# A change to a kernel

A Trainium2 kernel in raw Bass. Each change is traced through the code before it is run; then its result is given, and at the end why.

## The inputs

From the reference program:

~~~python
D_MODEL = 2048
BATCH = 1
SEQ = 256
DEPTH = 1
CHUNK = 64
MLSTM_HEADS = 8
MLSTM_WIDTH = D_MODEL
MLSTM_HEAD_DIM = MLSTM_WIDTH // MLSTM_HEADS
QK_CONV_WIDTH = 4
POOL_GROUPS = 4
POOL_WIDTH = D_MODEL // 2
POOL_GROUP_DIM = POOL_WIDTH // POOL_GROUPS
POOL_WINDOWS = (2, 4, 8, 16)
RMS_EPS = 1e-6
IN_SPLITS = (MLSTM_WIDTH, MLSTM_WIDTH, MLSTM_WIDTH, MLSTM_WIDTH, MLSTM_WIDTH,
             MLSTM_HEADS, MLSTM_HEADS, POOL_WIDTH, POOL_WIDTH, D_MODEL, D_MODEL)
IN_WIDTH = 5 * MLSTM_WIDTH + 2 * MLSTM_HEADS + 2 * POOL_WIDTH + 2 * D_MODEL
N_META = 16
D_MIX = D_MODEL
Q_BLOCK = 128
ROPE_THETA = 10000.0
A_HEADS = 8
A_QK_DIM = 64
A_V_DIM = 2 * A_QK_DIM
A_WIDTH = A_HEADS * A_V_DIM
B_HEADS = 8
B_Q_LORA = 512
B_KV_LORA = 256
B_NOPE = 128
B_ROPE = 64
B_V_DIM = 128
B_WIDTH = B_HEADS * B_V_DIM
A_Q_COLS = A_HEADS * 2 * A_QK_DIM
A_K_COLS = A_HEADS * 2 * A_QK_DIM
A_V_COLS = A_WIDTH
A_G_COLS = A_WIDTH
B_CQ_COLS = B_Q_LORA
B_CKV_COLS = B_KV_LORA
def setup_inputs(seed=0):
    out = dict(first_inputs(seed))
    for name, value in second_inputs(seed + 1).items():
        if name != "x":
            out[name + "_2"] = value
    return out
def setup_inputs(seed=0):
    import zlib
    import numpy as np
    out = dict(_drawn_inputs(seed))
    spreads = {}
    factors = {'mlstm_i_bias': 64.0,
     'qk_conv_b': 8.0,
     'mlstm_norm_w': 2.725,
     'attn_norm_w_2': 6.274,
     'diff_lambda_2': 2.871,
     'diff_subln_w_2': 32.357,
     'mla_q_norm_w_2': 8.0,
     'mla_kv_norm_w_2': 8.0,
     'final_norm_w_2': 8.195}
    for name, (base, spread) in spreads.items():
        noise = np.random.default_rng([zlib.crc32(name.encode()), seed]).standard_normal(out[name].shape)
        drawn = base * np.exp(spread * noise) if base else spread * noise
        out[name] = jnp.asarray(drawn.astype(out[name].dtype))
    for name, factor in factors.items():
        out[name] = (out[name] * factor).astype(out[name].dtype)
    return out
~~~

## The kernel

This version passes the check below. Parts that the changes do not touch are left out, as marked.

~~~python
import math
import numpy as np
import concourse.bass as bass
from concourse import mybir
F32 = mybir.dt.float32
F32R = mybir.dt.float32r
ACT = mybir.ActivationFunctionType
ALU = mybir.AluOpType
AX = mybir.AxisListType
P = 128
D = 2048
S = 256
META = 16
L2 = S + META
KC = D // P
TOK = S // P
H = 8
HD = D // H
VW = HD + 1
EPS = 1e-6
LAM0 = 0.8 - 0.6 * math.exp(-0.3 * 0)
MLA_SCALE = (128 + 64) ** -0.5
COLS = 512
SLOT_KC = 2
SLOT = SLOT_KC * COLS
RING = 4
LEAD = 3
GROUP = KC // SLOT_KC
STAGES = (
    ("QK", ("qk", "qk"), 4),
    ("V", ("v", "v"), 2),
    ("OZ", ("o", "z"), 4),
    ("UZ", ("u", "zb"), 2),
    ("MG", ("ga", "pa", "gb", "pb"), 4),
    ("WO", ("wo", "wo"), 2),
    ("CKQ", ("cq", "ckv"), 1),
    ("AK", ("ak", "ak"), 1),
    ("AV", ("av", "av"), 1),
    ("AQ", ("aq", "aq"), 1),
    ("UQ", ("uq", "uq", "ur"), 1),
    ("UKV", ("uk", "uk", "uv", "uv"), 1),
    ("G", ("g",), 4),
    ("W2", ("w2", "w2"), 2),
)
N_SLOTS = {"pb": 4, "uq": 2, "ur": 2, "uk": 1, "uv": 1}
def slots_of(kind):
    return N_SLOTS.get(kind, GROUP)
def first_slots():
    at, out = 0, {}
    for name, kinds, times in STAGES:
        out[name] = at
        at += times * sum(map(slots_of, kinds))
    return out, at
FIRST, SLOTS = first_slots()
GATE_W = 32 + H
SLOT_W = 1088
BY_FEATURE, BY_TOKEN, SECOND, SECOND_KEYS = (48, 512), (0, 512), (0, 528), (16, 528)
LAYOUT_OF = {"v": BY_TOKEN, "wo": BY_TOKEN, "uv": BY_TOKEN, "w2": BY_TOKEN, "cq": SECOND_KEYS, "ckv": SECOND_KEYS,
             "ak": SECOND_KEYS, "av": SECOND_KEYS, "aq": SECOND, "g": SECOND}
def slot_layouts():
    out = []
    for name, kinds, times in STAGES:
        of = [LAYOUT_OF.get(kind, BY_FEATURE) for kind in kinds for _ in range(slots_of(kind))] * times
        if name in ("V", "WO"):
            of[:LEAD] = out[-LEAD:]
        out += of
    return out
LAYOUTS = slot_layouts()
OUT_ORDER = (0, 2, 1, 3)
HIGH_AT = (("g", 0), ("g", 7), ("w2", 1), ("w2", 3))
LOW_AT = (("g", 1), ("w2", 0), ("w2", 2), ("w2", 4))
def slot_turn(n, r):
    return n // RING if isinstance(n, int) else (n - r) // RING
def align(n):
    return n + -n % 32
def packed(parts):
    at, out = 0, {}
    for name, n in parts:
        out[name] = (at, at + n)
        at += n
    return out, at
SMALL, SMALL_W = packed((
    ("norm_pre", 16), ("conv_w", 128), ("conv_b", 32), ("mnorm", 16), ("pscale", 8), ("attn_norm", 16),
    ("qnorm", 4), ("kvnorm", 2), ("subln", 1), ("ibias", 1), ("fbias", 1), ("lambda", 256), ("half", 4), ("ident", 128)))
K0 = 144
KEYS = K0 + L2
CONST, CONST_W = packed((
    ("ones", 128), ("dmask", 384), ("inv", 64), ("rel", KEYS),
    ("slope", 8), ("cos", L2), ("sin", L2), ("rot", 128)))
def build_program(nc, ctx, x, meta, w_stream, w_gates, pool_w, small_in, const_in, post_w, final_w, out):
    x1_dram = nc.dram_tensor("x1_kept", (P, TOK, D), F32, kind="Internal").ap()
    BASE = 16512
    R_X, R_C, R_Y, R_Z, R_V, R_T = 51200, 86016, 118784, 151552, 167936, 184384
    KB4 = 4096
    def sb(name, shape, dt, offset):
        return nc.alloc_sbuf_tensor_at(name, shape, dt, offset=BASE + offset)
    raw = [sb(f"raw{r}", [P, SLOT_KC, COLS], F32, r * KB4) for r in range(RING)]
    wh_at = [sb(f"wh{r}", [P, SLOT_W], F32R, RING * KB4 + r * 4 * SLOT_W) for r in range(RING)]
    wl_at = [sb(f"wl{r}", [P, SLOT_W], F32R, RING * KB4 + (RING + r) * 4 * SLOT_W) for r in range(RING)]
    def slot_view(slot, layout):
        first, pitch = layout
        return slot[:, first:first + SLOT_KC * pitch].rearrange("p (c n) -> p c n", n=pitch)[:, :, 0:COLS]
    xh = sb("xh", [P, KC, S], F32R, R_X)
    xl = sb("xl", [P, KC, S], F32R, R_X + 16384)
    qk = sb("qk", [P, 2 * KC, S], F32, R_C)
    yh = sb("yh", [P, KC, S], F32R, R_Y)
    yl = sb("yl", [P, KC, S], F32R, R_Y + 16384)
    xn = sb("xn", [P, TOK, D], F32, R_Y)
    xsq = sb("xsq", [P, TOK, D], F32, R_C)
    zh = sb("zh", [P, KC // 2, S], F32R, R_Z)
    zl = sb("zl", [P, KC // 2, S], F32R, R_Z + 8192)
    vn = sb("vn", [P, TOK, H * VW], F32, R_V)
    kst = sb("kst", [P, 2, S], F32, R_Z)
    darg = sb("darg", [P, 384], F32, R_Z + 2048)
    dmat = sb("dmat", [P, 384], F32, R_Z + 3584)
    pt = sb("pt", [P, 384], F32, R_Z + 5120)
    hn = sb("hn", [P, TOK, HD], F32, R_Z + 6656)
    mrow = sb("mrow", [H, S], F32, R_Z + 8704)
    rows = sb("rows", [H, 6, S], F32, R_Z + 9728)
    wg = sb("wg", [P, KC, GATE_W], F32, R_Z)
    wgh = sb("wgh", [P, KC, GATE_W], F32R, R_Z + 4 * KC * GATE_W)
    wgl = sb("wgl", [P, KC, GATE_W], F32R, R_Z + 8 * KC * GATE_W)
    mh = sb("mh", [P, KC, S], F32R, R_C)
    ml = sb("ml", [P, KC, S], F32R, R_C + 16384)
    upad = sb("upad", [P, 4, META + S], F32, R_C)
    wa = sb("wa", [P, 4, META + S], F32, R_C + 4352)
    wb = sb("wb", [P, 4, META + S], F32, R_C + 8704)
    pooled = sb("pooled", [P, 4, S], F32, R_C + 13056)
    poolw = sb("poolw", [P, 8, HD], F32, R_C + 17152)
    work = [sb(f"work{b}", [P, 4, S], F32, R_T + b * 4352) for b in range(4)]
    T2 = R_T + 4 * 4352
    small = sb("small", [P, SMALL_W], F32, T2)
    T3 = T2 + align(4 * SMALL_W)
    const = sb("const", [P, CONST_W], F32, T3)
    T4 = T3 + align(4 * CONST_W)
    cqn = sb("cqn", [P, TOK, COLS], F32, R_T)
    sqs = sb("sqs", [P, COLS], F32, R_T + 4352)
    sqk = sb("sqk", [P, 2, L2], F32, R_T + 4352)
    diagk = sb("diagk", [P, L2], F32, R_T + 2 * 4352)
    stat = sb("stat", [P, 144], F32, T4)
    x2h = sb("x2h", [P, KC, L2], F32R, R_X)
    x2l = sb("x2l", [P, KC, L2], F32R, R_X + 17408)
    metan = sb("metan", [META, D], F32, R_V)
    metasq = sb("metasq", [META, D], F32, R_T)
    metat = sb("metat", [P, KC, META], F32, R_V + 8192)
    aq = sb("aq", [P, H, S], F32, R_C)
    ak = sb("ak", [P, H, L2], F32, R_C + 8192)
    kn = sb("kn", [P, H, L2], F32, R_C + 16896)
    qp = sb("qp", [P, H // 2, S], F32, R_C + 25600)
    qst = [sb(f"qst{b}", [P, S], F32, R_C + 29696 + 1024 * b) for b in range(3)]
    kpe = sb("kpe", [P, L2], F32, T4 + 576)
    qhalf = [qst[0], small[:, slice(*SMALL["lambda"])]]
    avn = sb("avn", [P, 3, H * P], F32, R_Y)
    vbn = sb("vbn", [P, 3, H * P], F32, R_Y + 12288)
    qn = sb("qn", [P, H, S], F32, R_Y + 24576)
    ckvf = sb("ckvf", [P, 3, L2], F32, R_Z)
    avt = sb("avt", [P, H, L2], F32, R_Z + 4608)
    gates = sb("gates", [P, KC, S], F32, R_Z)
    cqh = sb("cqh", [P, 4, S], F32R, R_V)
    cql = sb("cql", [P, 4, S], F32R, R_V + 4096)
    KVP = 3 * P
    ckh = sb("ckh", [P, 2, KVP], F32R, R_V + 8192)
    ckl = sb("ckl", [P, 2, KVP], F32R, R_V + 8192 + 3072)
    oall = sb("oall", [P, KC, S], F32, R_V)
    W1, W2_, W3 = R_T + 4352, R_T + 2 * 4352, R_T + 3 * 4352
    sbd = sb("sbd", [P, 2, KEYS], F32, W1)
    ond = sb("ond", [P, TOK, P], F32, W1 + 3328)
    wmix = sb("wmix", [P, KEYS], F32, W2_)
    wt = sb("wt", [P, 384], F32, W2_ + 1664)
    wts = sb("wts", [META, S], F32, W2_ + 3200)
    pm = [sb(f"pm{b}", [P, KEYS], F32, W3 + 1664 * b) for b in range(2)]
    onm = sb("onm", [P, TOK, P], F32, W3 + 3328)
    oh = sb("oh", [P, KC, S], F32R, R_V)
    ol = sb("ol", [P, KC, S], F32R, R_Z)
    yn = sb("yn", [P, TOK, D], F32, R_C)
    finalw = sb("finalw", [P, D], F32, R_C + 16384)
    x1r = sb("x1r", [P, TOK, D], F32, R_Y)
    ps = nc.alloc_psum_tensor("ps", [P, 8, 512], F32)
    def sm(name, a=0, n=None):
        lo, hi = SMALL[name]
        return small[:, lo + a:lo + a + (n or hi - lo - a)]
    def cn(name, a=0, n=None, p=P):
        lo, hi = CONST[name]
        return const[0:p, lo + a:lo + a + (n or hi - lo - a)]
    ident = sm("ident")
    def spread(ap, n):
        return ap.unsqueeze(2).to_broadcast([ap.shape[0], ap.shape[1], n])
    on = sb("on", [P, TOK, D], F32, R_Z)
    postw = sb("postw", [P, D], F32, R_X)
    xr = sb("xr", [P, TOK, D], F32, R_Y)
    sems = {}
    def sem(name):
        if name not in sems:
            sems[name] = ctx.enter_context(nc.semaphore(name))
        return sems[name]
    raw_in = [sem(f"raw_in{r}") for r in range(RING)]
    wh_done = sem("wh_done")
    split_done = sem("split_done")
    slots_done = sem("slots_done")
    s_tile = sem("first_tile_summed")
    psum_free = [sem("psum_free0"), sem("psum_free1")]
    def wait(eng, s, v):
        if not isinstance(v, int) or v > 0:
            eng.wait_ge(s, v)
    def group_numbers():
        at, outp = 0, {}
        for name, kinds, times in STAGES:
            outp[name] = at
            at += times * len(kinds)
        return outp
    FIRST_G = group_numbers()
    def pe_group(pe, n, frees, out_at, moving, tiles, tokens, ring=0, kcs=KC, cols=COLS, before=None,
                 chunk=lambda kc: kc, first_tile_early=False, like=None):
        hi, lo = moving
        steps = [(k, range(len(tiles)) if tiles else [0]) for k in range(kcs // SLOT_KC)]
        if first_tile_early:
            steps = steps[:-RING] + [(k, [m]) for m in range(len(tiles)) for k, _ in steps[-RING:]]
        for k, turn_of in steps:
            if turn_of[0] == 0:
                if before:
                    before(k)
                wait(pe, split_done, n + k + 1)
            r = (ring + k) % RING
            layout = LAYOUTS[(n if like is None else like) + k]
            whr, wlr = slot_view(wh_at[r], layout), slot_view(wl_at[r], layout)
            def free(c, at):
                if k == 0 and c == 0:
                    for s, v, o in frees:
                        if o == at:
                            wait(pe, s, v)
            for c in range(SLOT_KC):
                kc = k * SLOT_KC + c
                a, z = kc == 0, kc == kcs - 1
                kc = chunk(kc)
                if tiles:
                    for m in turn_of:
                        o, t = out_at(m), tiles[m]
                        free(c, m)
                        pe.matmul(o, hi[:, kc, t], whr[:, c, 0:cols], start=a, stop=False)
                        pe.matmul(o, hi[:, kc, t], wlr[:, c, 0:cols], start=False, stop=False)
                        last = pe.matmul(o, lo[:, kc, t], whr[:, c, 0:cols], start=False, stop=z)
                else:
                    two = tokens.stop - tokens.start <= S
                    for j in range(cols // P):
                        f = slice(j * P, (j + 1) * P)
                        st = a and (j % 2 == 0 or not two)
                        free(c, j)
                        pe.matmul(out_at(j), whr[:, c, f], hi[:, kc, tokens], start=st, stop=False,
                                  skip_group_check=True)
                        pe.matmul(out_at(j), whr[:, c, f], lo[:, kc, tokens], start=False, stop=False,
                                  skip_group_check=True)
                        last = pe.matmul(out_at(j), wlr[:, c, f], hi[:, kc, tokens], start=False, stop=z,
                                         skip_group_check=True)
            if not tiles or turn_of[-1] == len(tiles) - 1:
                last.then_inc(slots_done, 1)
            elif k == kcs // SLOT_KC - 1:
                last.then_inc(s_tile, 1)
    def half_bank(parity):
        return lambda j: ps[:, 2 * parity + j // 2, (j % 2) * S:(j % 2) * S + S]
    def whole_bank(first, width=COLS):
        return lambda m: ps[:, first + m, 0:width]
    def banks(parity):
        return ps[:, 2 * parity:2 * parity + 2, :].rearrange("p b (j s) -> p (b j) s", j=2)
    s_x, s_small, s_const, s_wg = [sem("x_in0"), sem("x_in1")], sem("small_in"), sem("const_in"), sem("wg_in")
    s_x_squares, s_x_mean, s_rstd, s_x_normed = sem("x_squares"), sem("x_mean"), sem("x_rstd"), sem("x_normed")
    s_x_turned, s_x_high, s_x_low = sem("x_turned"), sem("x_high"), sem("x_low")
    s_wgh, s_wgl, s_gate_sums, s_gate_rows = sem("gate_w_high"), sem("gate_w_low"), sem("gate_sums"), sem("gate_rows")
    s_gate_log, s_gate_scanned, s_gate_bound, s_gate_turned, s_gate_columns = (sem("gate_log"), sem("gate_scanned"), sem("gate_bound"),
                                          sem("gate_turned"), sem("gate_columns"))
    s_conv_first, s_conv, s_conv_sigmoid, s_qk = sem("conv_first"), sem("conv_done"), sem("conv_sigmoid"), sem("qk_done")
    s_head_keys, s_head_scores, s_head_exponent, s_head_decay, s_head_weights, s_head_sums = (sem("head_keys"), sem("head_scores"), sem("head_exponent"),
                                             sem("head_decay"), sem("head_weights"), sem("head_sums"))
    s_head_denominator, s_head_squares, s_head_mean, s_head_rstd, s_head_normed, s_head_turned, s_head_kept = (sem("head_denominator"), sem("head_squares"), sem("head_mean"),
                                                     sem("head_rstd"), sem("head_normed"), sem("head_turned"),
                                                     sem("head_kept"))
    s_z_sigmoid, s_y = sem("z_sigmoid"), sem("y_done")
    s_u_kept, s_pool, s_pool_mixed, s_pool_w_in, s_zb_sigmoid, s_yb_done = (sem("u_kept"), sem("pooled"), sem("pool_mixed"), sem("pool_w_in"),
                                             sem("zb_sigmoid"), sem("yb_done"))
    s_ga, s_gb, s_merged = sem("ga_sigmoid"), sem("gb_sigmoid"), sem("merged")
    s_out_squares, s_post, s_x_again = sem("out_squares"), sem("post_w_in"), sem("x_again")
    s_out_mean, s_out_rstd, s_x1 = sem("out_mean"), sem("out_rstd"), sem("x1_done")
    s_out = sem("stored")
    s_meta, s_meta_squares, s_meta_mean, s_meta_rstd, s_meta_normed, s_meta_turned, s_meta_kept = (sem("meta_in"), sem("meta_squares"), sem("meta_mean"),
                                                      sem("meta_rstd"), sem("meta_normed"), sem("meta_turned"),
                                                      sem("meta_kept"))
    s_xkept, s_x1_squares, s_x1_mean, s_x1_rstd, s_x1_normed, s_x2_turned, s_x2_high, s_x2_low = (
        sem("x1_kept"), sem("x1_squares"), sem("x1_mean"), sem("x1_rstd"), sem("x1_normed"), sem("x2_turned"),
        sem("x2_high"), sem("x2_low"))
    s_cks, s_cksum, s_ckm, s_ckr, s_ckd, s_ckb, s_krm, s_ckl, s_kpe = (
        sem("ckv_squares"), sem("ckv_sums"), sem("ckv_mean"), sem("ckv_rstd"), sem("ckv_diagonal"),
        sem("ckv_spread"), sem("kr_rotated"), sem("ckv_low"), sem("kpe_done"))
    s_cqs, s_cqm, s_cqr, s_cqn, s_cqt, s_cql = (sem("cq_squares"), sem("cq_mean"), sem("cq_rstd"),
                                                sem("cq_normed"), sem("cq_turned"), sem("cq_low"))
    s_avt, s_avm, s_avn = sem("av_kept"), sem("av_turned"), sem("av_done")
    s_qpr, s_qpm, s_qp, s_l1, s_l2, s_lam = (sem("qp_raw"), sem("qp_rotated"), sem("qp_done"), sem("lambda_sums"), sem("lambda_exp"),
                                                   sem("lambda_done"))
    s_gsum, s_gs, s_gate = sem("gate_summed"), sem("gate_sigmoid"), sem("gate_done")
    pair = {name: sem("pair_" + name) for name in (
        "queries", "scores_d", "scores_m", "max_d", "exp_d", "mix", "max_m", "exp_m", "turned_d", "kept_d",
        "sums_d", "squares", "mean", "rstd", "scale", "normed_d", "back_d", "out_d", "turned_m", "kept_m",
        "sums_m", "inverse_m", "normed_m", "back_m", "out_m")}
    s_out_gated, s_out_high, s_out_low, s_final_w_in, s_x1_back, s_y_summed, s_y_squares, s_y_mean, s_y_rstd, s_y_scaled = (
        sem("out_gated"), sem("out_high"), sem("out_low"), sem("final_w_in"), sem("x1_back"), sem("y_summed"),
        sem("y_squares"), sem("y_mean"), sem("y_rstd"), sem("y_scaled"))
    s_one, s_pad = sem("vn_ones"), sem("pad_zeroed")
    block = ctx.enter_context(nc.Block())
    @block.sync
    def _(sp):
        sp.dma_start(xn[:, 0, :], x[0:P, :]).then_inc(s_x[0], 16)
        sp.dma_start(small[:, :], small_in).then_inc(s_small, 16)
        sp.dma_start(xn[:, 1, :], x[P:S, :]).then_inc(s_x[1], 16)
        for n in range(RING):
            sp.dma_start(raw[n][:, :, :], w_stream[n]).then_inc(raw_in[n], 16)
        sp.dma_start(wg[:, :, :], w_gates).then_inc(s_wg, 16)
        sp.dma_start(const[:, :], const_in).then_inc(s_const, 16)
        with sp.Fori(1, SLOTS // RING) as i:
            for r in range(RING):
                sp.wait_ge(split_done, i * RING + (r - RING + 1))
                sp.dma_start(raw[r][:, :, :], w_stream[bass.ds(i * RING + r, 1), :, :, :].rearrange(
                    "o p c n -> p (o c) n")).then_inc(raw_in[r], 16)
        for n in range(SLOTS - SLOTS % RING, SLOTS):
            sp.wait_ge(split_done, n - RING + 1)
            sp.dma_start(raw[n % RING][:, :, :], w_stream[n]).then_inc(raw_in[n % RING], 16)
        for c in range(4):
            m, q = c // 2, c % 2
            sp.wait_ge(s_y_scaled, c + 1)
            sp.dma_start(out[m * P:(m + 1) * P, q * 1024:(q + 1) * 1024], yn[:, m, q * 1024:(q + 1) * 1024]).then_inc(
                s_out, 16)
        sp.wait_ge(s_xkept, 16)
        sp.wait_ge(s_out, 4 * 16)
    @block.tensor
    def _(pe):
        def turn(o, i, n=P):
            return pe.transpose(o, i, ident[0:n, 0:n])
        def by_feature(rows_, made, s, parts):
            for m, b in parts:
                pe.wait_ge(made, 2 * m + b // 2 + 1)
                for c in range(4 * b, 4 * b + 4):
                    last = turn(ps[:, c // 2, (c % 2) * S + m * P:(c % 2) * S + (m + 1) * P],
                                rows_[:, m, c * P:(c + 1) * P])
                if m == TOK - 1:
                    last.then_inc(s, 1)
        last_block = [(m, 3) for m in range(TOK)]
        by_feature(xn, s_x_normed, s_x_turned, [(m, b) for m in range(TOK) for b in range(3)])
        def groups(name, i, moving, token_kinds=(), before=None):
            kinds = dict((a, b) for a, b, _ in STAGES)[name]
            per = sum(map(slots_of, kinds))
            off = 0
            in_loop = not isinstance(i, int)
            one = 1 if in_loop else i
            for j, kind in enumerate(kinds):
                by_token = kind in token_kinds
                pe_group(pe, FIRST[name] + i * per + off,
                         [(psum_free[j % 2], FIRST_G[name] // 2 + i * (len(kinds) // 2) + j // 2, 0)],
                         whole_bank(2 * (j % 2)) if by_token else half_bank(j % 2), moving[kind],
                         [slice(m * P, (m + 1) * P) for m in range(TOK)] if by_token else None, slice(0, S),
                         kcs=slots_of(kind) * SLOT_KC, like=FIRST[name] + one * per + off,
                         first_tile_early=name == "WO" and not in_loop and (i, j) == (1, 1), before=before and (lambda k, j=j, kind=kind: before(j, kind, k)))
                off += slots_of(kind)
        X, Y, Z = (xh, xl), (yh, yl), (zh, zl)
        def x_there(j, kind, k):
            if j == 0 and k == 1:
                by_feature(xn, s_x_normed, s_x_turned, last_block)
            pe.wait_ge(s_x_low, (k * SLOT_KC + SLOT_KC - 1) // 4 + 1)
        groups("QK", 0, {"qk": X}, before=x_there)
        with pe.Fori(1, 4) as i:
            groups("QK", i, {"qk": X})
        pe.wait_ge(s_wgl, 1)
        for kc in range(KC):
            o = ps[0:GATE_W, 4, 0:S]
            pe.matmul(o, wgh[:, kc, :], xh[:, kc, :], start=kc == 0, stop=False)
            pe.matmul(o, wgl[:, kc, :], xh[:, kc, :], start=False, stop=False)
            last = pe.matmul(o, wgh[:, kc, :], xl[:, kc, :], start=False, stop=kc == KC - 1)
# ... lines 374 to 411 left out
        def mix(i, j, k):
            if j == 1 and k == 6:
                pe.wait_ge(s_pool, i + 1)
                pe.wait_ge(s_pool_w_in, 16)
                wait(pe, s_yb_done, i)
                for jj in range(4):
                    for cc in range(2):
                        g = jj // 2
                        last = pe.matmul(ps[:, 4 + g, (jj % 2) * S:(jj % 2) * S + S],
                                         poolw[:, (2 * i + g) * 2 + cc, (jj % 2) * P:(jj % 2) * P + P],
                                         pooled[:, 2 * g + cc, :], start=cc == 0, stop=cc == 1)
                last.then_inc(s_pool_mixed, 1)
        for i in range(2):
            groups("UZ", i, {"u": X, "zb": X}, before=lambda j, kind, k: mix(i, j, k))
        def projected(j, kind, k):
            if kind == "pa" and k == 0:
                pe.wait_ge(s_y, 4)
            if kind == "pb" and k == 0:
                pe.wait_ge(s_yb_done, 2)
        with pe.Fori(0, 4) as i:
            groups("MG", i, {"ga": X, "pa": Y, "gb": X, "pb": Z}, before=projected)
        def merged_there(i, j, k):
            pe.wait_ge(s_merged, (k * SLOT_KC + SLOT_KC - 1) // 4 + 1)
            if i == 1 and j == 0 and k == 2:
                pe.wait_ge(s_meta_normed, 1)
                for c in range(KC):
                    last = turn(ps[:, 6, c * META:(c + 1) * META], metan[:, c * P:(c + 1) * P], META)
                last.then_inc(s_meta_turned, 1)
# ... lines 440 to 450 left out
        def x2_there(k):
            if k == 1:
                by_feature(on, s_x1_normed, s_x2_turned, last_block)
            pe.wait_ge(s_x2_low, (k * SLOT_KC + SLOT_KC - 1) // 4 + 1)
        def both():
            return [(psum_free[0], uses[0], 0), (psum_free[1], uses[1], 2)]
        def used(*parities):
            for parity in parities:
                uses[parity] += 1
# ... lines 460 to 540 left out
        def turned(w, s):
            for at, lo in ((0, 0), (P, K0), (2 * P, K0 + P)):
                turn(ps[:, 5, at:at + P], w[:, lo:lo + P])
            for at, lo in ((0, P), (P, K0 + 2 * P)):
                last = turn(ps[0:META, 6, at:at + P], w[:, lo:lo + META])
            last.then_inc(s, 1)
        def weighted(bank, v, h, s):
            hc = bass.ds(h * P, P)
            pe.matmul(ps[:, bank, 0:P], wt[:, 0:P], v[:, 0, hc], start=True, stop=False)
            pe.matmul(ps[:, bank, 0:P], wts[:, 0:P], v[0:META, 1, hc], start=False, stop=True)
            pe.matmul(ps[:, bank, P:2 * P], wt[:, P:2 * P], v[:, 0, hc], start=True, stop=False)
            pe.matmul(ps[:, bank, P:2 * P], wt[:, 2 * P:3 * P], v[:, 1, hc], start=False, stop=False)
            pe.matmul(ps[:, bank, P:2 * P], wts[:, P:2 * P], v[0:META, 2, hc], start=False, stop=True).then_inc(s, 1)
        def back(bank, o, s):
            for m in range(TOK):
                last = turn(ps[:, bank, m * P:(m + 1) * P], o[:, m, :])
            last.then_inc(s, 1)
# ... lines 558 to 587 left out
        def gate_group(q):
            pe_group(pe, FIRST["G"] + q * GROUP, [(s_gsum, q, 0)] if not isinstance(q, int) or q else [],
                     half_bank(0), X2, None, slice(META, L2), ring=FIRST["G"] % RING, like=FIRST["G"] + GROUP,
                     before=lambda k: quarter(q * 2 + k // 4, k % 4, k // 4))
# ... lines 592 to 597 left out
        for j in range(4):
            def out_there(k):
                if j == 0:
                    if k < 2:
                        quarter(H, k, 0)
                    pe.wait_ge(s_out_low, k // 2 + 1)
            pe_group(pe, FIRST["W2"] + j * GROUP, [(s_y_summed, 2 * (j - 1), 0)] if j >= 2 else [(s_gsum, 4, 0) if j else (pair["max_m"], H, 0)],
                     whole_bank(2 * (1 - j % 2)), (oh, ol), [slice(0, P), slice(P, S)], None,
                     ring=FIRST["W2"] % RING, before=out_there, first_tile_early=j == 3, chunk=lambda kc: OUT_ORDER[kc // 4] * 4 + kc % 4)
    def run(eng, split, evac, attend, attend_late, breaks):
# ... lines 608 to 646 left out
    def _(act):
        def drain():
            act.drain()
        def split(n, r, layout):
            act.wait_ge(raw_in[r], 16 * slot_turn(n, r) + 16)
            wait(act, slots_done, n - RING + 1)
            act.activation(slot_view(wh_at[r], layout), raw[r][:, :, :], ACT.Copy).then_inc(wh_done, 1)
# ... lines 654 to 658 left out
        def high_parts(hi, b, name, s):
            for j in range(4):
                c = 4 * b + j
                last = act.activation(hi[:, c, :], ps[:, c // 2, (c % 2) * S:(c % 2) * S + S], ACT.Copy,
                                      scale=sm(name, c, 1))
            last.then_inc(s, 1)
# ... lines 665 to 669 left out
        def out_squares(q, m):
            act.activation(ps[:, 4 + m, :], ps[:, 2 * (q % 2) + m, :], ACT.Square,
                           accum_out=stat[:, 12 + 4 * m + q:13 + 4 * m + q])
            act.drain()
        def y_squares(q, m):
            act.wait_ge(s_y_summed, 2 * q + m + 1)
            act.activation(sqs[:, :], yn[:, m, q * COLS:(q + 1) * COLS], ACT.Square,
                           accum_out=stat[:, 12 + 4 * m + q:13 + 4 * m + q])
            act.drain().then_inc(s_y_squares, 1)
# ... lines 679 to 782 left out
        def exps(parts, p, s):
            for x_, bias, total, scale in parts:
                act.activation(x_, x_, ACT.Exp, bias=bias, scale=scale, accum_out=total)
            act.drain().then_inc(s, 1)
# ... lines 787 to 790 left out
            def keep(s, t):
                act.wait_ge(t, p + 1)
                act.activation(wt[:, :], ps[:, 5, 0:384], ACT.Copy)
                act.activation(wts[:, :], ps[0:META, 6, 0:S], ACT.Copy)
                act.drain().then_inc(s, 1)
# ... lines 796 to 875 left out
            def x1_squares(c):
                m, q = c // 2, slice(c % 2 * 1024, c % 2 * 1024 + 1024)
                act.wait_ge(s_x1, c + 1)
                act.activation(work[0][:, :, :].rearrange("p a s -> p (a s)"), xr[:, m, q], ACT.Square,
                               scale=D ** -0.5, accum_out=stat[:, 44 + c:45 + c])
                act.drain().then_inc(s_x1_squares, 1)
# ... lines 882 to 898 left out
        def attend_late(kind, k, i, j):
            if kind == "g":
                quarter(i * 2 + k // 4, k % 4, k // 4, True)
            if kind == "w2" and i == 0 and j == 0 and k < 2:
                quarter(H, k, 0, True)
            if kind == "g" and isinstance(i, int) and i == 3 or kind == "w2" and i == 0 and j == 0:
                for turn, b in enumerate(OUT_ORDER):
                    if (kind, k) == HIGH_AT[turn]:
                        act.wait_ge(s_out_gated, turn + 1)
                        act.activation(oh[:, 4 * b:4 * b + 4, :], gates[:, 4 * b:4 * b + 4, :], ACT.Copy).then_inc(
                            s_out_high, 1)
        run(act, split, evac, attend, attend_late, {"CKQ": between})
# ... lines 911 to 913 left out
    def _(dve):
        tt, ts, stt = dve.tensor_tensor, dve.tensor_scalar, dve.scalar_tensor_tensor
        def drain():
            dve.drain()
        def split(n, r, layout):
            dve.wait_ge(wh_done, n + 1)
            tt(slot_view(wl_at[r], layout), raw[r][:, :, :], slot_view(wh_at[r], layout).bitcast(F32),
               ALU.subtract).then_inc(split_done, 1)
# ... lines 922 to 928 left out
        def low_parts(lo, hi, b, name, s):
            for j in range(4):
                c = 4 * b + j
                last = stt(out=lo[:, c, :], in0=ps[:, c // 2, (c % 2) * S:(c % 2) * S + S], scalar=sm(name, c, 1),
                           in1=hi[:, c, :].bitcast(F32), op0=ALU.mult, op1=ALU.subtract)
            last.then_inc(s, 1)
# ... lines 935 to 939 left out
        def split_high_low(hi, lo, src, s):
            dve.tensor_copy(hi, src)
            drain()
            tt(lo, src, hi.bitcast(F32), ALU.subtract).then_inc(s, 1)
        def y_sum(q, m):
            c = slice(q * COLS, (q + 1) * COLS)
            tt(yn[:, m, c], ps[:, 2 * (1 - q % 2) + m, :], x1r[:, m, c], ALU.add).then_inc(s_y_summed, 1)
# ... lines 947 to 1126 left out
        def attend(kind, k, i, j):
# ... lines 1128 to 1206 left out
            if kind == "g" and isinstance(i, int) and i == 3 or kind == "w2" and i == 0 and j == 0:
                for turn, b in enumerate(OUT_ORDER):
                    if (kind, k) == LOW_AT[turn]:
                        c = slice(4 * b, 4 * b + 4)
                        dve.wait_ge(s_out_high, turn + 1)
                        tt(ol[:, c, :], gates[:, c, :], oh[:, c, :].bitcast(F32), ALU.subtract).then_inc(s_out_low, 1)
            if kind == "qk" and isinstance(i, int) and j == 0 and k == 5:
                dve.wait_ge(s_wgh, 1)
# ... lines 1215 to 1274 left out
        def row_mean(m, s):
            dve.tensor_reduce(stat[:, 20 + m:21 + m], stat[:, 12 + 4 * m:16 + 4 * m], AX.X, ALU.add)
            drain()
            ts(stat[:, 20 + m:21 + m], stat[:, 20 + m:21 + m], 1.0 / D, EPS, ALU.mult, ALU.add).then_inc(s, 1)
        def between():
            c3 = slice(3 * COLS, D)
            def mean(m):
                dve.wait_ge(s_out_squares, 4 + m)
                row_mean(m, s_out_mean)
                tt(on[:, m, c3], ps[:, 2 + m, :], postw[:, c3], ALU.mult)
                if m == 1:
                    dve.drain().then_inc(psum_free[1], 1)
                else:
                    drain()
            def x1_rows(m):
                dve.wait_ge(s_out_rstd, m + 1)
                for q in (slice(0, D // 2), slice(D // 2, D)):
                    stt(out=xr[:, m, q], in0=on[:, m, q], scalar=stat[:, 22 + m:23 + m], in1=xr[:, m, q],
                        op0=ALU.mult, op1=ALU.add).then_inc(s_x1, 1)
            def x1_scale(m):
                dve.wait_ge(s_x1_squares, 2 * m + 2)
                ts(stat[:, 26 + m:27 + m], stat[:, 44 + 2 * m:45 + 2 * m], stat[:, 45 + 2 * m:46 + 2 * m], EPS,
                   ALU.add, ALU.add).then_inc(s_x1_mean, 1)
                dve.wait_ge(s_x1_rstd, m + 1)
                for q in (slice(0, D // 2), slice(D // 2, D)):
                    ts(on[:, m, q], xr[:, m, q], stat[:, 28 + m:29 + m], None, ALU.mult).then_inc(s_x1_normed, 1)
# ... lines 1301 to 1317 left out
        def attend_late(kind, k, i, j):
            if kind == "g":
                quarter(i * 2 + k // 4, k % 4, k // 4, True)
            if kind == "w2" and i == 0 and j == 0 and k < 2:
                quarter(H, k, 0, True)
            if kind == "g" and isinstance(i, int) and i == 3 or kind == "w2" and i == 0 and j == 0:
                for turn, b in enumerate(OUT_ORDER):
                    c = slice(4 * b, 4 * b + 4)
                    if (kind, k) == HIGH_AT[turn]:
                        drain()
                        tt(gates[:, c, :], gates[:, c, :], oall[:, c, :], ALU.mult).then_inc(s_out_gated, 1)
# ... lines 1329 to 1350 left out
        def set_down(h):
            e = small[0:H, bass.ds(SMALL["ident"][0] + h, 1)]
            pool.tensor_tensor(mrow[:, :], rows[:, 0, :], e.to_broadcast([H, S]), ALU.mult).then_inc(s_head_keys, 1)
            pool.tensor_copy(kst[:, :, :], qk[:, bass.ds(h * 2 + KC, 2), :]).then_inc(s_head_keys, 1)
        def rstd(h):
            pool.wait_ge(s_head_mean, h + 1)
            pool.tensor_tensor(stat[:, 8:10], stat[:, 6:8], half, ALU.pow).then_inc(s_head_rstd, 1)
# ... lines 1358 to 1388 left out
        def set_queries(p):
            pool.tensor_copy(qst[1][:, :], qn[:, bass.ds(p, 1), :].rearrange("p o s -> p (o s)")).then_inc(
                pair["queries"], 1)
            pool.drain()
            for b in range(2):
                r = slice(64 * b, 64 * b + 64)
                pool.tensor_copy(qhalf[b][r, :], aq[r, bass.ds(p, 1), :].rearrange("p o s -> p (o s)")).then_inc(
                    pair["queries"], 1)
            pool.drain()
        def set_rotated(t):
            pool.tensor_copy(qst[2][:, :], qp[:, bass.ds(t, 1), :].rearrange("p o s -> p (o s)")).then_inc(
                pair["queries"], 1)
        def pair_rstd(p, odd):
            b = 64 + 40 * odd
            pool.wait_ge(pair["mean"], p + 1)
            pool.tensor_tensor(stat[:, b + 22:b + 24], stat[:, b + 20:b + 22], half, ALU.pow).then_inc(pair["rstd"], 1)
# ... lines 1405 to 1431 left out
def small_array(v):
    a = np.zeros((P, SMALL_W), np.float32)
    def put(name, m):
        lo, hi = SMALL[name]
        a[:m.shape[0], lo:hi] = m
# ... lines 1437 to 1449 left out
    put("lambda", np.tile(v["diff_lambda_2"].reshape(1, 256), (P, 1)))
    return a
def gates_array(w):
    a = np.zeros((P, KC, GATE_W), np.float32)
    w = w.reshape(KC, P, 2 * H).transpose(1, 0, 2)
    a[:, :, 0:H], a[:, :, 32:GATE_W] = w[:, :, 0:H], w[:, :, H:]
    return a
def const_array():
    a = np.zeros((P, CONST_W), np.float32)
    def put(name, m):
        lo, hi = CONST[name]
        a[:m.shape[0], lo:hi] = m
# ... lines 1462 to 1467 left out
    put("inv", np.tile(inv, (P, 1)))
# ... lines 1469 to 1472 left out
    put("slope", np.tile(slopes, (P, 1)))
# ... lines 1474 to 1476 left out
    put("cos", np.tile(np.cos(ang), (4, 1)))
    put("sin", np.tile(np.sin(ang), (4, 1)))
# ... lines 1479 to 1486 left out
    def groups(w):
        k, n = w.shape
        return w.reshape(k // (SLOT_KC * P), SLOT_KC, P, n // COLS, COLS).transpose(3, 0, 2, 1, 4)
# ... lines 1490 to 1513 left out
def kernel(**v):
# ... lines 1515 to 1519 left out
    arrays = {
# ... lines 1521 to 1527 left out
        "post_w": np.tile(v["norm_post_w"].reshape(1, D), (P, 1)),
        "final_w": np.tile(v["final_norm_w_2"].reshape(1, D), (P, 1)),
    }
    nc = bacc.Bacc("TRN2", target_bir_lowering=False, num_devices=1)
    args = [nc.dram_tensor(f"in_{name}", a.shape, mybir.dt.from_np(a.dtype), kind="ExternalInput").ap()
            for name, a in arrays.items()]
    out = nc.dram_tensor("out", (S, D), F32, kind="ExternalOutput").ap()
# ... lines 1535 to 1539 left out
~~~

## The check

Each version is built for the chip and then run in the instruction-level simulator with its race detector on. The run must end, and the outputs must be finite and agree with the reference within bounds. A version can fail by a data race, a semaphore race, a deadlock, NaN or inf, wrong values, a read of memory that it has not written, or a refusal by the build. The simulator fills memory that was never written with NaN and refuses most reads of bytes that still belong to an earlier tile.

## Change 1, to the kernel above

~~~diff
--- before.py
+++ after.py
@@ -54,7 +54,7 @@
 FIRST, SLOTS = first_slots()
 GATE_W = 32 + H
 SLOT_W = 1088
-BY_FEATURE, BY_TOKEN, SECOND, SECOND_KEYS = (48, 512), (0, 512), (0, 528), (16, 528)
+BY_FEATURE, BY_TOKEN, SECOND, SECOND_KEYS = (16, 512), (0, 512), (0, 528), (16, 528)
 LAYOUT_OF = {"v": BY_TOKEN, "wo": BY_TOKEN, "uv": BY_TOKEN, "w2": BY_TOKEN, "cq": SECOND_KEYS, "ckv": SECOND_KEYS,
              "ak": SECOND_KEYS, "av": SECOND_KEYS, "aq": SECOND, "g": SECOND}
 def slot_layouts():
@@ -170,7 +170,7 @@
     wts = sb("wts", [META, S], F32, W2_ + 3200)
     pm = [sb(f"pm{b}", [P, KEYS], F32, W3 + 1664 * b) for b in range(2)]
     onm = sb("onm", [P, TOK, P], F32, W3 + 3328)
-    oh = sb("oh", [P, KC, S], F32R, R_V)
+    oh = sb("oh", [P, KC, S + 1], F32R, R_V)[:, :, 0:S]
     ol = sb("ol", [P, KC, S], F32R, R_Z)
     yn = sb("yn", [P, TOK, D], F32, R_C)
     finalw = sb("finalw", [P, D], F32, R_C + 16384)
~~~

### Trace

1. The diff, hunk by hunk.
 - Hunk 1: `BY_FEATURE` goes from `(48, 512)` to `(16, 512)`. It touches the column start inside `wh_at[r]` and `wl_at[r]` for kinds using that layout.
 - Hunk 2: `oh` at `R_V` becomes `[P, KC, S + 1]` sliced to `[:, :, 0:S]`. Chunk pitch goes from 1024 to 1028 bytes. No semaphore changes.

2. Hunk 1, bounds. `slot_view` takes `first:first + 2*512`, so columns 16 to 1040 of `SLOT_W` 1088. `SECOND_KEYS` still ends at 16 + 1056 = 1072. Everything is inside the slot.

3. Hunk 1, agreement of writer and reader. Could a writer use one start and the PE another? ACT writes `slot_view(wh_at[r], layout)`, DVE writes `slot_view(wl_at[r], layout)`, and the PE reads with `LAYOUTS[...]`. All come from the same tuple. `LAYOUTS` is built by kind name, and the `of[:LEAD] = out[-LEAD:]` copy at V and WO carries the new tuple along. For slot 0 the start is 16 on both sides; for a V slot after `LEAD` it is 0 on both.

4. Hunk 1, reuse. A slot is rewritten after `wait(act, slots_done, n - RING + 1)`: slot 4 waits for 1, slot 40 for 37. The count covers the whole slot whatever its columns. DVE follows `wh_done`. The new start opens no unordered overlap, and a start at byte 64 is aligned to fp32.

5. Hunk 2, size. 16 * 257 * 4 = 16448 bytes. `R_V` 167936 + 16448 = 184384 = `R_T`, so the tensor ends exactly where `work[0]` and `cqn` begin. `vn` had the same size (2 * 8 * 257 * 4 = 16448). The last element used ends at 15 * 1028 + 1024 = 16444. No spill.

6. Hunk 2, operand legality. `oh[:, 4*b:4*b+4, :]` has steps of 257 and 1 elements within a partition; dim 0 is still the tensor's row. Each chunk starts at a multiple of 4 bytes, which meets the element-alignment rule of the Trainium skill's SBUF page. PE, ACT and DVE all index the same view, so the values of `oh` are placed consistently.

7. Hunk 2, aliasing. `oall = sb("oall", [P, KC, S], F32, R_V)` sits under `oh`, with pitch 1024. Before the change chunk c of each covered the same bytes. Is each `oh` block now still written only over consumed `oall` bytes? The order is `OUT_ORDER = (0, 2, 1, 3)`:
 - Turn 0, b = 0: `oh` chunks 0 to 3 cover bytes 0 to 3*1028 + 1024 = 4108. `oall` chunks 0 to 3 end at 4096. Bytes 4096 to 4108 are `oall[:, 4, 0:3]`.
 - Turn 1, b = 2: `oh` chunks 8 to 11 cover 8224 to 12332. `oall` chunk 12 starts at 12288, so 44 bytes, `oall[:, 12, 0:11]`, are hit.
 - Turn 2, b = 1: 4112 to 8220; it reaches 28 bytes of `oall` chunk 8, consumed at turn 1.
 - Turn 3, b = 3: 12336 to 16444, nothing pending.

8. When are those bytes read? DVE gates with `tt(gates[:, c, :], gates[:, c, :], oall[:, c, :], ALU.mult)`. `HIGH_AT` places turn 0 at ("g", 0), turn 1 at ("g", 7), turn 2 (chunks 4 to 7) at ("w2", 1), turn 3 (chunks 12 to 15) at ("w2", 3). ACT writes `oh` for turn 0 after `s_out_gated` reaches 1, and DVE waits `s_out_high` 1 at `LOW_AT` ("g", 1), long before gating chunk 4. So `oall[:, 4, 0:3]` holds `oh[:, 3, 253:256]` when it is multiplied. Likewise `oall[:, 12, 0:11]` holds the end of `oh` chunk 11, with `s_out_high` 2 waited at ("w2", 0).

9. Does something write chunk 4 or 12 after the `oh` write and repair it? The writers of `oall` lie in left-out parts of `quarter`. If they came later they would instead overwrite the tail of `oh` chunks 3 and 11, which the PE still reads in W2. Either order leaves wrong data.

10. Would it be reported as a race? The write at turn 0 and the read at turn 2 are joined by `s_out_high`; turn 1 and turn 3 likewise. The gating has `drain()` before it, and ACT follows `s_out_gated`. From the printed lines the accesses are ordered. The bytes are finite and were written, so neither NaN nor an unwritten read follows.

11. Size of the error. Tokens 0 to 2 get 128 foreign features of 2048, and tokens 0 to 10 another 128. These go through `w2` into whole rows of `yn`, and the row mean too. An error of about a quarter of the attention part in rows 0 to 2 is far above rounding of a split fp32 product, though the residual dilutes it.

12. Weighing. Hunk 1 is harmless. Hunk 2 fits to the byte but shifts `oh` over unread `oall` chunks 4 and 12 on every schedule. The forecast is finite, wrong values; an unseen ordering edge for `oall` leaves a small chance of a race report first.

Verdict before the run: it gives wrong values (chance of passing: 4 in 100).

### Result

The version read memory that it had not written, or went out of bounds.

~~~text
RuntimeError: Attempt to read data for sbuf tensor oall_122 (id: 79) accessed memory that's potentially conflicting with
  - oh_131 (line 96, 
~~~

## Trying a fix

Steps 7 and 8 found the overlap; the message, cut after `oh_131 (line 96, `, names it as a refused `oall_122` read. Line 96, the `return` of `sb`, belongs to the `oh` entry. Both tensors need one pitch, so `oall` takes `S + 1` too.

~~~diff
--- before.py
+++ after.py
@@ -162,5 +162,5 @@
     ckh = sb("ckh", [P, 2, KVP], F32R, R_V + 8192)
     ckl = sb("ckl", [P, 2, KVP], F32R, R_V + 8192 + 3072)
-    oall = sb("oall", [P, KC, S], F32, R_V)
+    oall = sb("oall", [P, KC, S + 1], F32, R_V)[:, :, 0:S]
     W1, W2_, W3 = R_T + 4352, R_T + 2 * 4352, R_T + 3 * 4352
     sbd = sb("sbd", [P, 2, KEYS], F32, W1)
~~~

Chunk c of both tensors now starts at 1028 * c, so each `oh` block lands only on `oall` chunks already multiplied into `gates`. The padded `oall` also ends exactly at `R_T`. Left-out writers of `oall` likely index single chunks and should accept the view; one that flattens several chunks would be refused. The printed `w_stream` load indexes a view with `bass.ds` and merges a size-one dimension, which makes that risk modest. Chance of passing: 87 in 100.

The patched version passed the check.

The run confirms that a common pitch of `S + 1` removes the refused read and that the left-out lines accept the padded view, which the forecast had guessed at; the patched version was not run on a chip. The patch cures the fault, adds no wait and keeps both hunks; `oall` grows by 64 bytes, up to `R_T`.

## Why change 1 failed

The deciding rule is the stated check: most reads of bytes that meanwhile belong to another tensor are refused at the read, and this read of `oall` was. Before the change both tensors had a pitch of 1024 bytes, so an `oh` block covered exactly the `oall` block that had been multiplied before `s_out_gated` rose. The first read to meet foreign bytes is likely turn 2.

A chip, by the code's own addresses (not run), would multiply the gates by pieces of `oh`.

The trace in hindsight. Step 10 is the false one: "The bytes are finite and were written, so neither NaN nor an unwritten read follows." No NaN is needed: the check also refuses "most reads of bytes that still belong to an earlier tile". It stops the run at the read, before any output is compared. Step 12's forecast of finite, wrong values and the verdict, as predictions of this check, are false with it.

Step 11 calls the error "about a quarter of the attention part" with no support. Tokens 0 to 2 have 256 of 2048 features foreign, an eighth, and the size of the error was never computed. Steps 7 and 8 hold and decide the case. The clearance of `(16, 512)` in steps 2 to 4 agrees with the patched version, which keeps it and passes.

To carry over. When one of two tensors that share bytes gets a different pitch, compare block ends byte by byte in the order of consumption. If an early write, ordered before the read, reaches unread bytes of the other tensor, and nothing writes them again through that tensor before the read, expect the simulator, which refuses most such reads though not all, to refuse the later read rather than to report wrong values.
